# A change to a kernel

A Trainium2 kernel in Tile. Each change is traced through the code before it is run; then its result is given, and at the end why.

## The inputs

From the reference program:

~~~python
D_MODEL = 1024
BATCH = 1
SEQ = 512
DEPTH = 1
DEC_BATCH = 8
DEC_SEQ = 8
PAST_LEN = 4096
PAGE_SIZE = 128
N_META = 16
D_POOL = D_MODEL
POOL_WINDOWS = (2, 4, 8, 16)
N_POOL_GROUPS = len(POOL_WINDOWS)
POOL_GROUP_DIM = D_POOL // N_POOL_GROUPS
POOL_BUF = max(POOL_WINDOWS) - 1
D_INNER = 2 * D_MODEL
SSD_HEAD_DIM = 64
SSD_HEADS = D_INNER // SSD_HEAD_DIM
SSD_GROUPS = 4
HEADS_PER_GROUP = SSD_HEADS // SSD_GROUPS
D_STATE = 128
CONV_WIDTH = 4
CONV_DIM = D_INNER + 2 * SSD_GROUPS * D_STATE
CHUNK = 128
D_FF = 2816
FFN_CONV_WIDTH = 3
EPS = 1e-6
OFF_U = 0
OFF_Z = OFF_U + D_POOL
OFF_XBC = OFF_Z + D_INNER
OFF_DT = OFF_XBC + CONV_DIM
OFF_GA = OFF_DT + SSD_HEADS
OFF_GB = OFF_GA + D_MODEL
D_IN_TOTAL = OFF_GB + D_MODEL
kernel_name = 'hybrid_pool_ssd_convffn_step'
_first_inputs = setup_inputs
_narrow_inputs = setup_inputs
~~~

The reference program's inputs, by name, type and shape:

~~~text
x_prompt: float32 [1, 512, 1024]
x_sample: float32 [8, 8, 1024]
state_pool: float32 [1, 8, 15, 1024]
state_conv: float32 [1, 8, 3, 3072]
state_ssm: float32 [1, 8, 32, 64, 128]
state_ffn: float32 [1, 8, 2, 5632]
meta_tokens: float32 [16, 1024]
norm1_w: float32 [1, 1024]
w_in: float32 [1, 1024, 8224]
pool_w: float32 [1, 4, 256, 256]
pool_scale: float32 [1, 1024]
w_pool_out: float32 [1, 1024, 1024]
conv_w: float32 [1, 4, 3072]
conv_b: float32 [1, 3072]
dt_bias: float32 [1, 32]
a_log: float32 [1, 32]
d_skip: float32 [1, 32]
ssd_norm_w: float32 [1, 2048]
w_ssd_out: float32 [1, 2048, 1024]
w_o: float32 [1, 1024, 1024]
norm2_w: float32 [1, 1024]
w_up: float32 [1, 1024, 5632]
ffn_conv_w: float32 [1, 3, 5632]
ffn_conv_b: float32 [1, 5632]
w_down: float32 [1, 2816, 1024]
final_norm_w: float32 [1024]
~~~

## The kernel

This version passes the check below. Parts that the changes do not touch are left out, as marked.

~~~python
from contextlib import ExitStack
import concourse.bass as bass
import concourse.tile as tile
from concourse import mybir
from concourse.masks import make_identity
from concourse._compat import with_exitstack
F32 = mybir.dt.float32
F32R = mybir.dt.float32r
AF = mybir.ActivationFunctionType
ALU = mybir.AluOpType
NMETA, NP, NB, NJ = 16, 512, 8, 8
LP = NMETA + NP
NS = NB * NJ
T = LP + NS
A0 = 14
NA = T - A0
NY = T - NMETA
DM = 1024
KD = DM // 128
OFF_Z, OFF_X, OFF_B, OFF_C, OFF_DT, OFF_GA, OFF_GB = 1024, 3072, 5120, 5632, 6144, 6176, 7200
DFF = 2816
NF = DFF // 128
EPS = 1e-6
FULL = ((0, 296), (296, 592))
ALIVE = ((14, 304), (304, 592))
WBUFS = 2
PXB = 5
GHALF = ((0, 288), (288, 576))
CHUNKS = ((0, 128), (128, 128), (256, 128), (384, 128), (512, 80))
@with_exitstack
def hybrid_step(
    ctx: ExitStack,
    tc: tile.TileContext,
    x_prompt, x_sample, state_pool, state_conv, state_ssm, state_ffn, meta_tokens,
    norm1_w, w_in, pool_w, pool_scale, w_pool_out, conv_w, conv_b, dt_bias, a_log, d_skip,
    ssd_norm_w, w_ssd_out, w_o, norm2_w, w_up, ffn_conv_w, ffn_conv_b, w_down, final_norm_w,
    o_yp, o_ys, o_pp, o_pc, o_ph, o_pf, o_sp, o_sc, o_sh, o_sf,
):
    nc = tc.nc
    V, S, G, PE, DMA = nc.vector, nc.scalar, nc.gpsimd, nc.tensor, nc.sync
    cp = ctx.enter_context(tc.tile_pool(name="cp", bufs=1))
    wp = ctx.enter_context(tc.tile_pool(name="wp", bufs=1))
    ep = ctx.enter_context(tc.tile_pool(name="ep", bufs=1))
    sp = ctx.enter_context(tc.tile_pool(name="sp", bufs=1))
    pp = ctx.enter_context(tc.tile_pool(name="pp", bufs=1, space=bass.MemoryType.PSUM))
    dp = ctx.enter_context(tc.tile_pool(name="dp", bufs=1, space=bass.MemoryType.DRAM))
    count = [0]
    def nm(s):
        count[0] += 1
        return f"{s}{count[0]}"
    def slot(shape, dt=F32):
        return sp.tile(shape, dt, tag="T", bufs=9, name=nm("t"))
    def big(shape, dt=F32):
        return sp.tile(shape, dt, tag="S", bufs=20, name=nm("s"))
    def ext_tile(w=728):
        return ep.tile([128, w], F32, tag="ext", bufs=3, name=nm("ext"))
    def acc_tile(shape=(128, 620)):
        return ep.tile(list(shape), F32, tag="acc", bufs=3, name=nm("acc"))
    def tmp_tile(shape=(128, 512)):
        return ep.tile(list(shape), F32, tag="tmp", bufs=3, name=nm("tmp"))
    def mm_tile():
        return pp.tile([128, 512], F32, tag="mm", bufs=8 - PXB, name=nm("mm"))
    def px_tile():
        return pp.tile([128, 512], F32, tag="px", bufs=PXB, name=nm("px"))
    def f(ap):
        return ap.bitcast(F32)
    raws = {}
    def load_w(src, k0, kb, cols):
        key = (id(src), k0, kb, cols)
        if key not in raws:
            n = sum(w for _, w in cols)
            wr = wp.tile([128, 2048], F32, tag="wr", bufs=2, name=nm("wr"))[:, :kb * n].rearrange("p (k c) -> p k c", k=kb)
            o = 0
            for c, w in cols:
                DMA.dma_start(
                    out=wr[:, :, o:o + w],
                    in_=src[k0 * 128:(k0 + kb) * 128, c:c + w].rearrange("(k p) c -> p k c", p=128),
                )
                o += w
            if len(raws) == 2:
                del raws[next(iter(raws))]
            raws[key] = wr
        return raws[key]
    def split_w(wr, kb, n, spare=None):
        if spare:
            both = spare([128, 4, 128], F32R)
            wh, wl = both[:, 0:2, :], both[:, 2:4, :]
        else:
            wh = wp.tile([128, 8, 128], F32R, tag="wh", bufs=WBUFS, name=nm("wh"))
            wl = wp.tile([128, 8, 128], F32R, tag="wl", bufs=WBUFS, name=nm("wl"))
        S.activation(wh[:, :kb, :n], wr, AF.Copy)
        V.tensor_tensor(wl[:, :kb, :n], wr, f(wh[:, :kb, :n]), ALU.subtract)
        return wh, wl
    def mm3(o, w, k, m, act, a, b, first, last):
        (wh, wl), (hi, lo) = w, act
        PE.matmul(o, wl[:, k, :m], hi[:, a:b], start=first, stop=False)
        PE.matmul(o, wh[:, k, :m], hi[:, a:b], start=False, stop=False)
        PE.matmul(o, wh[:, k, :m], lo[:, a:b], start=False, stop=last)
    pend, due = [], []
    class Unit:
        def __init__(self, raw, at, kbs, acts, halves, post, n=128):
            self.raw, self.at, self.kbs, self.acts, self.halves, self.post, self.n = raw, at, kbs, acts, halves, post, n
            self.ws, self.k_outer, self.new, self.late, self.spare = None, False, mm_tile, False, big
            self.mate, self.mates = None, False
        def split(self):
            if self.ws is None:
                wr = self.raw() if callable(self.raw) else load_w(*self.raw)
                self.ws, k0 = [], 0
                for kb in self.kbs:
                    w = split_w(wr[:, k0:k0 + kb, self.at:self.at + self.n], kb, self.n, self.spare if kb == 2 else None)
                    self.ws += [(w, k) for k in range(kb)]
                    k0 += kb
                self.pss = []
        def product(self, halves=None, piece=None):
            acts, K = self.acts(), len(self.ws)
            if halves is None:
                halves = self.halves
            if not piece:
                self.pss += [self.new() for _ in halves]
            pss = self.pss[-len(halves):]
            cuts = [1] * K if self.k_outer else self.kbs
            k0 = 0
            if piece is not None:
                k0, cuts = sum(cuts[:piece]), cuts[piece:piece + 1]
            for kb in cuts:
                for (a, b), ps in zip(halves, pss):
                    for k in range(k0, k0 + kb):
                        w, i = self.ws[k]
                        mm3(ps[:self.n, :b - a], w, i, self.n, acts[k], a, b, k == 0, k == K - 1)
                k0 += kb
        def finish(self):
            for fn in due:
                fn()
            due.clear()
            now = pend[:]
            pend.clear()
            if self.late:
                due.append(lambda: self.post(self.pss))
            else:
                self.post(self.pss)
            due[:0] = [fn() for fn in now]
    def run(seq, nxt_units=()):
        units = [x for x in seq if isinstance(x, Unit)] + list(nxt_units)[:2]
        for u in units[:2]:
            u.split()
        i = 2
        for x in seq:
            if isinstance(x, Unit):
                if x.mate:
                    x.product(piece=0)
                    x.mate.product(piece=0)
                    x.product(piece=1)
                elif x.mates:
                    x.product(piece=1)
                else:
                    x.product()
                x.finish()
                if i < len(units):
                    units[i].split()
                i += 1
            else:
                x()
    def weave(units, steps):
        out, done = [], 0
        for i, u in enumerate(units):
            out.append(u)
            upto = (len(steps) * (i + 1)) // len(units)
            out += steps[done:upto]
            done = upto
        return out + steps[done:]
    def pairs(n, dt, new=big):
        return [new([128, 2, T], dt) for _ in range(n // 2)]
    def blk(tiles, k):
        return tiles[k // 2][:, k % 2, :]
    def inv_root(v4, tmp, out):
        S.activation(tmp, v4, AF.Sqrt)
        V.reciprocal(out, tmp)
        V.tensor_tensor(out, out, v4, ALU.mult)
        V.tensor_tensor(out, out, tmp, ALU.add)
        V.reciprocal(out, out)
    def load_x(c):
        xt = slot([128, DM])
        if c == 0:
            DMA.dma_start(out=xt[0:16, :], in_=meta_tokens[:, :])
            DMA.dma_start(out=xt[16:128, :], in_=x_prompt[0, 0:112, :])
        elif c < 4:
            DMA.dma_start(out=xt, in_=x_prompt[0, 128 * c - 16:128 * c + 112, :])
        else:
            DMA.dma_start(out=xt[0:16, :], in_=x_prompt[0, 496:512, :])
            DMA.dma_start(out=xt[16:80, :], in_=x_sample.rearrange("b j d -> (b j) d"))
        return xt
    n1r = slot([1, DM])
    DMA.dma_start(out=n1r, in_=norm1_w[0:1, :])
    xts = [load_x(0)]
    n1b = slot([128, DM])
    xts += [load_x(c) for c in range(1, 5)]
    ident = cp.tile([128, 128], F32, name="ident")
    make_identity(nc, ident)
    ones = cp.tile([128, 128], F32, name="ones")
    V.memset(ones, 1.0)
    eps4 = cp.tile([128, 2], F32, name="eps4")
    V.memset(eps4, EPS / 4)
    S.activation(eps4[:, 1:2], eps4[:, 0:1], AF.Sqrt)
    hnh, hnl = pairs(KD, F32R), pairs(KD, F32R)
    nv = cp.tile([128, 3, 8], F32, name="nv")
    POOLED, xin = (2, 4), list(xts)
    def tile_sq(c):
        q = CHUNKS[c][1]
        v, tmp = (nv[:q, i, c:c + 1] for i in range(2))
        S.activation(big([128, DM])[:q, :], xin[c][:q, :], AF.Square, accum_out=v)
        S.activation(tmp, v, AF.Sqrt, scale=0.25 / DM, bias=eps4[:q, 0:1])
    def tile_root(c):
        q = CHUNKS[c][1]
        v, tmp, r = (nv[:q, i, c:c + 1] for i in range(3))
        V.tensor_scalar(v, v, 0.25 / DM, EPS / 4, op0=ALU.mult, op1=ALU.add)
        V.reciprocal(r, tmp)
        V.scalar_tensor_tensor(r, r, v, tmp, op0=ALU.mult, op1=ALU.add)
        V.reciprocal(r, r)
    def tile_weight(c):
        q = CHUNKS[c][1]
        xw = big([128, DM])
        G.tensor_tensor(xw[:q, :], xts[c][:q, :], n1b[:q, :], ALU.mult)
        xts[c] = xw
    def tile_norm(c):
        q = CHUNKS[c][1]
        xt, r = xts[c][:q, :], nv[:q, 2, c:c + 1]
        if c in POOLED:
            S.activation(xt, xt, AF.Copy, scale=r)
        else:
            V.scalar_tensor_tensor(xt, xt, r, n1b[:q, :], op0=ALU.mult, op1=ALU.mult)
    turned = {}
    def tile_turn(c):
        q = CHUNKS[c][1]
        turned[c] = []
        for h in range(4):
            ps = px_tile().rearrange("p (k t) -> p k t", k=4)
            turned[c].append(ps)
            for k in range(2):
                PE.transpose(ps[:, k, :q], xts[c][:q, (2 * h + k) * 128:(2 * h + k + 1) * 128], ident[:q, :q])
    def tile_split(c):
        t0, q = CHUNKS[c]
        for h, ps in enumerate(turned[c]):
            hi, lo = hnh[h][:, :, t0:t0 + q], hnl[h][:, :, t0:t0 + q]
            S.activation(hi, ps[:, 0:2, :q], AF.Copy)
            V.tensor_tensor(lo, ps[:, 0:2, :q], f(hi), ALU.subtract)
    def spread_w():
        for u in range(2):
            ps = mm_tile()
            PE.matmul(ps, ones[0:1, :], n1r[:, 512 * u:512 * u + 512], start=True, stop=True)
            V.tensor_copy(n1b[:, 512 * u:512 * u + 512], ps)
    def warm_up(n):
        ps = mm_tile()
        for _ in range(n):
            PE.matmul(ps[:, 0:128], ones, ones, start=True, stop=True)
    hn = [(blk(hnh, k), blk(hnl, k)) for k in range(KD)]
    def in_units(cols, halves, post, n=128):
        out = []
        for i, c in enumerate(cols):
            if i % 2 == 0:
                two = cols[i:i + 2]
                if len(two) == 2 and two[1] == two[0] + 128:
                    load = ((two[0], 256),)
                else:
                    load = tuple((x, n) for x in two)
            out.append(Unit((w_in_m, 0, KD, load), 128 * (i % 2), [KD], lambda: hn, halves,
                            lambda pss, i=i: post(i, pss), n))
        return out
    def mat_units(src, k0, kbs, wide, acts, halves, post):
        out = []
        for m in range(KD):
            out.append(Unit((src, k0, sum(kbs), ((128 * wide * (m // wide), 128 * wide),)), 128 * (m % wide), kbs,
                            acts, halves, lambda pss, m=m: post(m, pss)))
        return out
    w_in_m, w_po_m, w_so_m, w_o_m, w_up_m, w_dn_m = (w[0] for w in (w_in, w_pool_out, w_ssd_out, w_o, w_up, w_down))
    plT = slot([128, 8, 124])
    prm = cp.tile([128, 8, 4], F32, name="prm")
    scT = cp.tile([128, 24, 29], F32, tag="feat", name="scT")
    rows = []
    def load_params():
        DMA.dma_start(out=o_sp[0, :, 0:7, :], in_=state_pool[0, :, 8:15, :])
        r = big([124, DM])
        DMA.dma_start(out=r[0:120, :], in_=state_pool[0].rearrange("b r c -> (b r) c"))
        DMA.dma_start(out=r[120:121, :], in_=pool_scale[0:1, :])
        DMA.dma_start(out=r[121:122, :], in_=norm2_w[0:1, :])
        DMA.dma_start(out=r[122:124, :], in_=ssd_norm_w[0].rearrange("(r c) -> r c", r=2))
        rows.append(r)
        for q in range(3):
            r = big([29, DM])
            cs = slice(q * DM, (q + 1) * DM)
            DMA.dma_start(out=r[0:24, :], in_=state_conv[0].rearrange("b r c -> (b r) c")[:, cs])
            DMA.dma_start(out=r[24:28, :], in_=conv_w[0, :, cs])
            DMA.dma_start(out=r[28:29, :], in_=conv_b[0:1, cs])
            rows.append(r)
    def params():
        for h in range(2):
            ps = px_tile()[:, :4 * 124].rearrange("p (k r) -> p k r", k=4)
            for k in range(4):
                PE.transpose(ps[:, k, :], rows[0][:, (4 * h + k) * 128:(4 * h + k + 1) * 128], ident[:124, :124])
            S.activation(plT[:, 4 * h:4 * h + 4, :], ps, AF.Copy)
        G.tensor_copy(prm, plT[:, :, 120:124])
        for q in range(3):
            ps = px_tile()[:, :8 * 29].rearrange("p (k r) -> p k r", k=8)
            for k in range(8):
                PE.transpose(ps[:, k, :], rows[1 + q][:, k * 128:(k + 1) * 128], ident[:29, :29])
            S.activation(scT[:, 8 * q:8 * q + 8, :], ps, AF.Copy)
        G.tensor_scalar(scT[:, :, 24:29], scT[:, :, 24:29], 0.5, None, op0=ALU.mult)
    def pscale(k):
        return prm[:, k, 0:1]
    def n2w(k):
        return prm[:, k, 1:2]
    def ssdw(k):
        return prm[:, k % 8, 2 + k // 8:3 + k // 8]
    WD = 224
    TAIL = slice(128, WD)
    hv = cp.tile([32, 2], F32, name="hv")
    for i, src in enumerate((dt_bias, d_skip)):
        DMA.dma_start(out=hv[:, i:i + 1], in_=src[0].rearrange("(h o) -> h o", o=1))
    al = cp.tile([128, 1], F32, name="al")
    for c in range(4):
        DMA.dma_start(out=al[32 * c:32 * c + 32, :], in_=a_log[0].rearrange("(h o) -> h o", o=1))
    cumD = dp.tile([4, 32, 128], F32, name="cumD")
    cumDt = dp.tile([32, 96], F32, name="cumDt")
    ecumD = dp.tile([4, 32, 128], F32, name="ecumD")
    ecumDt = dp.tile([32, 96], F32, name="ecumDt")
    TK = cp.tile([128, 3, 160], F32, name="TK")
    ecp = cp.tile([128, 2, 32], F32, name="ecp")
    spr = cp.tile([128, 304], F32, name="spr")
    el = spr[:, 0:160]
    elS = spr[:, 160:288].rearrange("p (b k) -> p b k", b=8)
    Dq = spr[:, 288:304]
    dd = {}
    def dt_post(i, pss):
        wa, wb = slot([128, 4, WD + 1]), slot([128, 4, WD + 1])
        xb, e, s, s2 = (wa[:, i, :WD] for i in range(4))
        G.memset(xb, 0.0)
        G.tensor_scalar(wa[:, 1, WD:WD + 1], al, -1.0, None, op0=ALU.mult)
        p0, p1 = pss
        for c in range(5):
            o = xb[32 * c:32 * c + 32, 0:128] if c < 4 else xb[0:32, TAIL]
            ps = p0[:32, 128 * c:128 * c + 128] if c < 2 else p1[:32, 128 * c - 256:128 * c - 128] if c < 4 else p1[:32, 240:336]
            V.tensor_scalar(o, ps, hv[:, 0:1], None, op0=ALU.add)
        S.activation(e, xb, AF.Abs)
        ea = wa[:, 1, :]
        S.activation(ea, ea, AF.Exp, scale=-1.0)
        dd.update(wa=wa, wb=wb)
    def dt_chain():
        wa, wb = dd["wa"], dd["wb"]
        xb, e, s, s2 = (wa[:, i, :WD] for i in range(4))
        V.tensor_scalar(s, e, 2.0, None, op0=ALU.add)
        V.reciprocal(s, s)
        V.tensor_tensor(s, s, e, ALU.mult)
        V.tensor_tensor(s2, s, s, ALU.mult)
        p = e
        V.tensor_scalar(p, s2, 1.0 / 15, None, op0=ALU.mult)
        for d in (13, 11, 9, 7, 5, 3):
            V.scalar_tensor_tensor(p, p, 1.0 / d, s2, op0=ALU.add, op1=ALU.mult)
        V.scalar_tensor_tensor(p, p, 1.0, s, op0=ALU.add, op1=ALU.mult)
        V.tensor_scalar(xb, xb, 0.0, None, op0=ALU.max)
        dt, da, cum, ecum = (wb[:, i, :WD] for i in range(4))
        V.scalar_tensor_tensor(dt, p, 2.0, xb, op0=ALU.mult, op1=ALU.add)
# ... lines 361 to 378 left out
        V.tensor_tensor(dtw, dtw, dt, ALU.mult)
        for d, dtl, src in ((cumD, cumDt, cum), (ecumD, ecumDt, ecum)):
            S.dma_start(out=d.rearrange("c h t -> (c h) t"), in_=src[:, 0:128])
            S.dma_start(out=dtl[:, :], in_=src[0:32, TAIL])
        dd.update(dt=dt, cum=cum, ecum=ecum, dtw=dtw)
    def dt_spread():
        dt, cum, ecum, dtw = dd["dt"], dd["cum"], dd["ecum"], dd["dtw"]
        i32 = ident[:32, :32]
        pa, pb = px_tile(), px_tile()
        for i, src in enumerate((cum, dt, dtw)):
            PE.transpose(pa[:, 128 * i:128 * i + 128], src[:, 0:128], ident)
            PE.transpose(pb[:96, 32 * i:32 * i + 32], src[0:32, TAIL], i32)
        S.activation(TK[:, :, 0:128], pa[:, 0:384].rearrange("p (i r) -> p i r", i=3), AF.Copy)
        S.activation(TK[:96, :, 128:160], pb[:96, 0:96].rearrange("p (i r) -> p i r", i=3), AF.Copy)
# ... lines 393 to 397 left out
        G.tensor_copy(ecpad[:, :, :, 0:8], ecum[0:32, 160:WD].rearrange("h (u b j) -> h u b j", u=2, b=4))
        pc = px_tile()
        for u in range(2):
            PE.transpose(pc[:, 32 * u:32 * u + 32], scr[:32, 128 * u:128 * u + 128], i32)
        S.activation(ecp, pc[:, 0:64].rearrange("p (u h) -> p u h", u=2), AF.Copy)
        V.tensor_reduce(par, i32.rearrange("p (k e) -> p e k", e=2), axis=mybir.AxisListType.X, op=ALU.add)
        V.tensor_reduce(half, i32.rearrange("p (k e) -> p k e", e=2), axis=mybir.AxisListType.X, op=ALU.add)
        V.tensor_copy(scr[:32, 256:384].rearrange("p (e k) -> p e k", e=2), par.unsqueeze(2).to_broadcast([32, 2, 64]))
        G.tensor_scalar(dg, ident, ecum[:, 127:128], None, op0=ALU.mult)
# ... lines 407 to 410 left out
        )
        G.tensor_scalar(hrow[:, 160:176], half, hv[:, 1:2], None, op0=ALU.mult)
        pd = px_tile()
        PE.matmul(pd[:, 0:128], ones, dg, start=True, stop=True)
        PE.matmul(pd[:, 128:160], ones[:32, :], hrow[:, 0:32], start=True, stop=True)
        PE.matmul(pd[:, 160:304], scr[:32, 256:384], hrow[:, 32:176], start=True, stop=True)
        S.activation(spr, pd[:, :304], AF.Copy)
    cm = cp.tile([128, 128], F32, name="cm")
    G.memset(cm, 1.0)
    G.affine_select(out=cm, in_=cm, pattern=[[1, 128]], compare_op=ALU.is_ge, fill=0.0, base=0, channel_multiplier=-1)
    tm = cp.tile([96, 96], F32, name="tm")
    G.memset(tm, 1.0)
    G.affine_select(out=tm, in_=tm, pattern=[[1, 96]], compare_op=ALU.is_ge, fill=0.0, base=0, channel_multiplier=-1)
    G.affine_select(out=tm[:, 32:96], in_=tm[:, 32:96], pattern=[[-8, 8], [0, 8]], compare_op=ALU.is_ge, fill=0.0,
                    base=-32, channel_multiplier=1)
    bm = cp.tile([96, 4], F32, name="bm")
    b0 = bm[0:32, :]
    G.memset(b0, 1.0)
    G.affine_select(out=b0, in_=b0, pattern=[[-8, 4]], compare_op=ALU.is_ge, fill=0.0, base=0, channel_multiplier=1)
    G.affine_select(out=b0, in_=b0, pattern=[[8, 4]], compare_op=ALU.is_ge, fill=0.0, base=7, channel_multiplier=-1)
# ... lines 431 to 434 left out
    SEG = 15 + NJ
    W = 15 + LP + NB * SEG
    def u_post(k, pss, halves=FULL):
        p0, p1 = pss
        ext = ext_tile(W + 1)
        smp = ext[:, 15 + LP:W].rearrange("p (b r) -> p b r", b=NB)
        G.memset(ext[:, 0:15], 0.0)
        G.tensor_copy(smp[:, :, 0:15], plT[:, k, 0:120].rearrange("p (b r) -> p b r", b=NB))
        m = halves[0][1]
        S.activation(ext[:, 15:15 + m], p0[:, :m], AF.Copy)
        S.activation(ext[:, 15 + m:543], p1[:, :LP - m], AF.Copy)
        S.activation(smp[:, :, 15:23], p1[:, LP - m:T - m].rearrange("p (b j) -> p b j", b=NB), AF.Copy)
        G.tensor_copy(un[:, k, 0:15], ext[:, 528:543])
        G.tensor_copy(un[:, k, 15:79].rearrange("p (b j) -> p b j", b=NB), smp[:, :, 15:23])
        if k % 2 == 0:
            dh.extend(pairs(2, F32R))
            dl.extend(pairs(2, F32R))
        g = k // 2
        win = 2 << g
        cur, step = ext, 1
        while step < win:
            nxt = ext_tile(W + 1)
            lo = 2 * step - 1
            V.tensor_tensor(nxt[:, lo:W], cur[:, lo:W], cur[:, lo - step:W - step], ALU.add)
            cur, step = nxt, 2 * step
        d = acc_tile()
        V.scalar_tensor_tensor(d[:, A0:LP], cur[:, 15 + A0:15 + LP], 1.0 / win, ext[:, 15 + A0:15 + LP],
                               op0=ALU.mult, op1=ALU.subtract)
        V.scalar_tensor_tensor(
            d[:, LP:T].rearrange("p (b j) -> p b j", b=NB),
            cur[:, 15 + LP:W].rearrange("p (b r) -> p b r", b=NB)[:, :, 15:23], 1.0 / win, smp[:, :, 15:23],
            op0=ALU.mult, op1=ALU.subtract)
        if win == 16:
            V.scalar_tensor_tensor(d[:, 14:15], cur[:, 29:30], 1.0 / 15, ext[:, 29:30], op0=ALU.mult, op1=ALU.subtract)
        S.activation(blk(dh, k)[:, A0:T], d[:, A0:T], AF.Copy)
        V.tensor_tensor(blk(dl, k)[:, A0:T], d[:, A0:T], f(blk(dh, k)[:, A0:T]), ALU.subtract)
    def u_state():
        urow = slot([79, DM])
        for h in range(2):
            ps = px_tile()
            for k in range(4):
                PE.transpose(ps[:79, 128 * k:128 * k + 128], un[:, 4 * h + k, :], ident)
            S.activation(urow[:, 512 * h:512 * h + 512], ps[:79, :], AF.Copy)
        DMA.dma_start(out=o_pp[0, 0], in_=urow[0:15, :])
        for b in range(NB):
            DMA.dma_start(out=o_sp[0, b, 7:15, :], in_=urow[15 + 8 * b:23 + 8 * b, :])
    def pool_post(m, pss):
        if m % 2 == 0:
            plh.extend(pairs(2, F32R))
            pll.extend(pairs(2, F32R))
        for (a, b), ps in zip(ALIVE, pss):
            hi, lo = blk(plh, m)[:, a:b], blk(pll, m)[:, a:b]
            S.activation(hi, ps[:, :b - a], AF.Copy, scale=pscale(m))
            V.scalar_tensor_tensor(lo, ps[:, :b - a], pscale(m), f(hi), op0=ALU.mult, op1=ALU.subtract)
    pool_m = []
    def pool_load():
        for i in range(2):
            t = slot([128, 2, 2, 256])
            for e in range(2):
                DMA.dma_start(out=t[:, e], in_=pool_w[0, 2 * i + e].rearrange("(k p) c -> p k c", p=128))
            pool_m.append(t)
    pool_units = [
        Unit(lambda m=m: pool_m[m // 4][:, m // 2 % 2], 128 * (m % 2), [2],
             lambda g=m // 2: [(blk(dh, 2 * g + i), blk(dl, 2 * g + i)) for i in range(2)], ALIVE,
             lambda pss, m=m: pool_post(m, pss))
        for m in range(KD)
    ]
    for u in pool_units:
        u.spare = slot
    mAD = dp.tile([KD, 128, NA], F32, name="mAD")
    gAD = dp.tile([KD, 128, NA], F32, name="gAD")
    tbD = dp.tile([KD, 128, NA], F32, name="tbD")
    def ga_post(m, pss):
        t = acc_tile()
        for (a, b), ps in zip(ALIVE, pss):
            S.activation(t[:, a - A0:b - A0], ps[:, :b - a], AF.Tanh, scale=0.5)
        DMA.dma_start(out=gAD[m], in_=t[:, :NA])
    def a_post(m, pss):
        t = ext_tile()
        DMA.dma_start(out=t[:, :NA], in_=gAD[m])
        for (a, b), ps in zip(ALIVE, pss):
            v = t[:, a - A0:b - A0]
            V.scalar_tensor_tensor(v, v, 1.0, ps[:, :b - a], op0=ALU.add, op1=ALU.mult)
        DMA.dma_start(out=mAD[m], in_=t[:, :NA])
    def gb_post(m, pss):
        t = acc_tile()
        for (a, b), ps in zip(ALIVE, pss):
            S.activation(t[:, a - A0:b - A0], ps[:, :b - a], AF.Tanh, scale=0.5)
        DMA.dma_start(out=tbD[m], in_=t[:, :NA])
    ncv = []
    xs, bcs = [], []
    def rows_at(dst, R, K, n, kb):
        k0 = kb - kb % n
        m = min(n, K - k0)
        return dst[:, R * k0 + kb - k0:R * (k0 + m):m].rearrange("p (i r) -> p i r", i=9)
    def conv_unit(kb, pss, dst):
# ... lines 531 to 538 left out
        if not ncv:
            ncv.append(big([128, 27 * 24]))
        G.tensor_copy(rows_at(ncv[0], 27, 24, 4, kb),
                      ext[:, 528:627].rearrange("p (i r) -> p i r", i=9)[:, :, 0:3])
# ... lines 543 to 554 left out
    def conv_post(g, i, pss):
        if i == 0:
            bcs.append(big([128, 2, T]))
        if i == 2:
            xs.extend(pairs(4, F32))
        kb = (16 + g, 20 + g, 4 * g, 4 * g + 1, 4 * g + 2, 4 * g + 3)[i]
        conv_unit(kb, pss, bcs[g][:, i, :] if i < 2 else blk(xs, 4 * g + i - 2))
    def conv_units(g):
        cols = [OFF_B + 128 * g, OFF_C + 128 * g] + [OFF_X + 128 * (4 * g + i) for i in range(4)]
        return in_units(cols, FULL, lambda i, pss: conv_post(g, i, pss))
    def rows_out(src, R, K, n, outs):
        for i, k0 in enumerate(range(0, K, n)):
            m = min(n, K - k0)
            if i % 4 == 0:
                ps, rw = px_tile(), slot([R * n, 4, 128])
            cs = slice(128 * (i % 4), 128 * (i % 4) + 128)
            PE.transpose(ps[:R * m, cs], src[:, R * k0:R * (k0 + m)], ident)
            S.activation(rw[:R * m, i % 4], ps[:R * m, cs], AF.Copy)
            for r0, r, out in outs:
                DMA.dma_start(out=out[:, 128 * k0:128 * (k0 + m)].rearrange("r (k c) -> r k c", c=128),
                              in_=rw[r0 * m:(r0 + r) * m, i % 4])
    def conv_states():
        rows_out(ncv[0], 27, 24, 4, ((0, 3, o_pc[0, 0]), (3, 24, o_sc[0].rearrange("b r c -> (b r) c"))))
    def rows_of(state, b, hs):
        return state[0, b, hs].rearrange("h p n -> (h p) n").rearrange("(j q) n -> q j n", q=128)
    def ssd_steps(g):
        hs = slice(8 * g, 8 * g + 8)
        st = {}
        def bt(i):
            return bcs[g][:, i, :]
        def x_(j):
            return blk(xs, 4 * g + j)
        def x2_(i):
            return xs[2 * g + i]
        def begin():
            st["hT"] = cp.tile([128, 512], F32, tag="hT", bufs=2, name=nm("hT"))
        def local(c):
            t0, q = (LP - 32, 96) if c == 4 else CHUNKS[c]
            ts_ = slice(t0, t0 + q)
            B, C = bt(0), bt(1)
            seg = slot([128, 8, 128])
            sg = seg[:q, :, :q]
            src = cumDt[hs, :] if c == 4 else cumD[c, hs, :]
            DMA.dma_start(out=sg, in_=src.unsqueeze(0).to_broadcast([q, 8, q]))
            sums_ = TK[:q, 0, 32 * c + 8 * g:32 * c + 8 * g + 8]
            V.tensor_tensor(sg, sg, sums_.unsqueeze(2).to_broadcast([q, 8, q]), ALU.max)
            for h in range(8):
                S.activation(seg[:q, h, :q], seg[:q, h, :q], AF.Exp, scale=-1.0, bias=sums_[:, h:h + 1])
            psc = px_tile()
            PE.matmul(psc[:q, 0:q], B[:, ts_], C[:, ts_], start=True, stop=True)
            PE.transpose(psc[:q, 128:256], B[:, ts_], ident)
# ... lines 606 to 609 left out
            xb = ep.tile([96, 640], F32, tag="xb", bufs=1, name=nm("xb")) if c == 4 else xp[:, 512:1152]
            S.activation(xb[:q, 512:640], psc[:q, 128:256], AF.Copy)
            psx = px_tile()
            for j in range(4):
                PE.transpose(psx[:q, 128 * j:128 * j + 128], x_(j)[:, ts_], ident)
            for i, o in enumerate((xp[:q, 0:512], xb[:q, 0:512])):
                V.tensor_tensor(o.rearrange("p (h d) -> p h d", h=8), psx[:q, :].rearrange("p (h d) -> p h d", h=8),
                                TK[:q, i + 1, 32 * c + 8 * g:32 * c + 8 * g + 8].unsqueeze(2).to_broadcast([q, 8, 64]),
                                ALU.mult)
            st[c] = seg, xp, xb
        def inside(c):
            t0, q = (LP - 32, 96) if c == 4 else CHUNKS[c]
            seg, xp, _ = st[c]
            skip = LP - 16 - t0 if c == 4 else 0
            psy = px_tile().rearrange("p (j t) -> p j t", j=4)
            for j in range(4):
                for e_ in range(2):
# ... lines 627 to 632 left out
        def decays(c):
            nt = 16 if c == 4 else 128
            ecb = slot([128, 4, 128])
            src = (ecumDt[hs, 16:32] if c == 4 else ecumD[c, hs, :]).rearrange("(j e) t -> e j t", e=2)
            for e_ in range(2):
                DMA.dma_start(out=ecb[64 * e_:64 * e_ + 64, :, :nt], in_=src[e_:e_ + 1].to_broadcast([64, 4, nt]))
            return ecb
        def carry(c):
            t0, nt = (LP - 16, 16) if c == 4 else (CHUNKS[c][0], 128)
            hT = st["hT"]
            if c:
                psi = px_tile().rearrange("p (j t) -> p j t", j=4)
                for j in range(4):
                    PE.matmul(psi[:, j, :nt], hT[:, 128 * j:128 * j + 128], bt(1)[:, t0:t0 + nt], start=True, stop=True)
            psS = px_tile()
            xb = st.pop(c)[2]
            if c == 4:
                Bq = ep.tile([96, 128], F32, tag="b3", bufs=1, name=nm("b3"))
# ... lines 651 to 666 left out
        def sample_turn(u):
# ... lines 668 to 675 left out
            for b in range(4):
                psT = px_tile()
                for j in range(4):
                    PE.transpose(psT[:, 128 * j:128 * j + 128], h0s[b // 2][:, b % 2, j, :], ident)
                st["turned"] = S.activation(st["hS"][b // 2][:, b % 2, :], psT, AF.Copy)
        def sample_in(u):
            if u == 0:
                Cp = ep.tile([128, NB, 32], F32, tag="Cp", bufs=1, name=nm("Cp"))
# ... lines 684 to 686 left out
            hS = st.pop("hS")
            psI = px_tile()
            for b in range(4):
                mm = PE.matmul(psI[32 * b:32 * b + 32, :], st["Cp"][:, 4 * u + b, :], hS[b // 2][:, b % 2, :], start=True, stop=True)
                tc.add_manual_dep(mm.ins, st["turned"].ins.name,
                                  mybir.DependencyInfo(mybir.DependencyClass.NoSync, mybir.DependencyReason.DATA),
                                  reason="the four stay together")
            t = tmp_tile()
            V.tensor_tensor(t.rearrange("p (h d) -> p h d", h=8), psI.rearrange("p (h d) -> p h d", h=8),
                            ecp[:, u, hs].unsqueeze(2).to_broadcast([128, 8, 64]), ALU.mult)
            psU = px_tile()
            for j in range(4):
                PE.transpose(psU[:, 128 * j:128 * j + 128], t[:, 128 * j:128 * j + 128], ident)
# ... lines 700 to 702 left out
        def sample_x(u):
            xb = st[4][2][32 + 32 * u:64 + 32 * u, :]
            XB = slot([96, 2, 512], F32R)
# ... lines 706 to 708 left out
            b3 = ep.tile([96, 128], F32R, tag="b3", bufs=1, name=nm("b3"))
# ... lines 710 to 716 left out
        def sample_out(u):
            h0s, XB = st["h0"], st["XB"]
            for j in range(4):
                psN = px_tile()
                PE.matmul(psN, XB[:, 0, 128 * j:128 * j + 128], XB[:, 1, :], start=True, stop=True)
                for i in range(2):
                    v = h0s[i][:, :, j, :]
                    for b in range(2):
                        S.activation(v[:, b], v[:, b], AF.Copy, scale=elS[:, 4 * u + 2 * i + b, 4 * g + j:4 * g + j + 1])
                    V.tensor_tensor(v, v, psN[:, 256 * i:256 * i + 256].rearrange("p (b n) -> p b n", b=2), ALU.add)
            for b in range(4):
                DMA.dma_start(out=rows_of(o_sh, 4 * u + b, hs), in_=h0s[b // 2][:, b % 2])
        def end():
            psH = px_tile()
            for j in range(4):
                PE.transpose(psH[:, 128 * j:128 * j + 128], st["hT"][:, 128 * j:128 * j + 128], ident)
            hO = tmp_tile()
            S.activation(hO, psH, AF.Copy)
            DMA.dma_start(out=rows_of(o_ph, 0, hs), in_=hO.rearrange("q (j n) -> q j n", j=4))
        def go(fn, *a):
            return lambda: fn(*a)
        def ahead(c):
            st["e", c] = decays(c)
# ... lines 740 to 751 left out
    def rnorm(sq, n, use):
        ps = px_tile()
        for c, a in enumerate(NC5):
            PE.matmul(ps[:116, c:c + 1], sq[:, a:a + 116], ones[:, 0:1], start=True, stop=True)
        w = ep.tile([116, 3, 8], F32, tag="rn", bufs=1, name=nm("rn"))
# ... lines 757 to 759 left out
        def spread():
            pa, pb = px_tile(), px_tile()
            for c in range(5):
                o = pb[:, 0:116] if c == 4 else pa[:, 116 * c:116 * c + 116]
                PE.transpose(o, r[:, c:c + 1].to_broadcast([116, 128]), ident[:116, :116])
            use(pa[:, 0:464], 0, 464)
            use(pb[:, 2:116], 464, NA)
        return spread
    sums = {}
    def square_sum(key, src):
        if key not in sums:
            sums[key] = ep.tile([128, NA], F32, tag="sqs", bufs=1, name=nm("sqs"))
            S.activation(sums[key], src, AF.Square)
        else:
            t = acc_tile()
            S.activation(t[:, :NA], src, AF.Square)
            G.tensor_tensor(sums[key], sums[key], t[:, :NA], ALU.add)
    yn = []
    def z_post(k, pss):
        v = blk(xs, k)
        t = acc_tile()
        for (a, b), ps in zip(ALIVE, pss):
            w = t[:, a - A0:b - A0]
            S.activation(w, ps[:, :b - a], AF.Tanh, scale=0.5)
            V.scalar_tensor_tensor(w, w, 1.0, ps[:, :b - a], op0=ALU.add, op1=ALU.mult)
        V.scalar_tensor_tensor(v[:, A0:T], t[:, :NA], 0.5, v[:, A0:T], op0=ALU.mult, op1=ALU.mult)
        square_sum(k // 4, v[:, A0:T])
        if k % 4 == 3:
            pend.append(lambda: y_norm(k // 4))
    def y_norm(g):
        def use(r, a, b):
            for i in range(4 * g, 4 * g + 4):
                w = blk(xs, i)[:, A0 + a:A0 + b]
                V.scalar_tensor_tensor(w, w, ssdw(i), r, op0=ALU.mult, op1=ALU.mult)
        return rnorm(sums[g], 512, use)
    def y_split(g):
        yh, yl = pairs(4, F32R), pairs(4, F32R, slot)
        for i in range(4):
            w = blk(xs, 4 * g + i)[:, A0:T]
            hi, lo = blk(yh, i)[:, A0:T], blk(yl, i)[:, A0:T]
            S.activation(hi, w, AF.Copy)
            V.tensor_tensor(lo, w, f(hi), ALU.subtract)
            yn.append((blk(yh, i), blk(yl, i)))
    EARLY = ((0, 256), (256, 592))
    WARM = 6
    dt_unit = in_units([OFF_DT], EARLY, dt_post, 32)[0]
    u_units = in_units([128 * i for i in range(8)], FULL, u_post)
    for u in u_units[0:2]:
        u.raw = w_in_m, 0, KD, ((u.raw[3][0][0] + u.at, 128),)
        u.at = 0
    u_units[0].post = lambda pss: u_post(0, pss, EARLY)
    G_ = [conv_units(g) for g in range(4)]
    a_units = mat_units(w_po_m, 0, [8], 2, lambda: [(blk(plh, k), blk(pll, k)) for k in range(KD)], ALIVE, a_post)
    ga = in_units([OFF_GA + 128 * i for i in range(8)], ALIVE, ga_post)
    gb = in_units([OFF_GB + 128 * i for i in range(8)], ALIVE, gb_post)
    z = in_units([OFF_Z + 128 * i for i in range(16)], ALIVE, z_post)
    first = [dt_unit, u_units[0]]
    with tc.manual_schedule():
        warm_up(3)
        spread_w()
        warm_up(WARM)
        tile_sq(0)
        tile_root(0)
        tile_norm(0)
        tile_sq(1)
        tile_turn(0)
        tile_weight(2)
        tile_root(1)
        tile_norm(1)
        tile_sq(2)
        tile_split(0)
        tile_turn(1)
        tile_root(2)
        tile_sq(3)
        first[0].split()
        tile_split(1)
        tile_norm(2)
        tile_weight(4)
        tile_root(3)
        first[0].new = first[1].new = mm_tile
        first[0].product(EARLY[0:1])
        tile_turn(2)
        first[1].split()
        load_params()
        tile_norm(3)
        tile_sq(4)
        tile_split(2)
        tile_turn(3)
        first[1].product(EARLY[0:1])
        tile_root(4)
        tile_split(3)
        tile_norm(4)
        tile_turn(4)
        tile_split(4)
        first[0].new = first[1].new = px_tile
        first[0].product(EARLY[1:2])
        u_units[1].split()
        first[1].product(EARLY[1:2])
    dt_unit.finish()
    params()
    u_units[0].finish()
    def mix(a, b):
        out = sorted([((i + 0.5) / len(a), 0, x) for i, x in enumerate(a)] + [((i + 0.5) / len(b), 1, x) for i, x in enumerate(b)],
                     key=lambda t: t[:2])
        return [x for _, _, x in out]
    seq = u_units[1:2] + [dt_chain] + u_units[2:5] + [dt_spread] + u_units[5:6] + [pool_load] + u_units[6:] + G_[0][:2] + [u_state] + mix(ga, pool_units) + G_[0][2:]
    seq += weave(a_units + G_[1], ssd_steps(0))
    seq += weave(mix(G_[2], z[0:4]), ssd_steps(1))
    seq += weave(mix(G_[3], z[4:8]), ssd_steps(2))
    seq += weave([*gb[:2], *z[8:12], *gb[2:5]], ssd_steps(3))
    seq += [lambda: conv_states(), z[12], z[13], lambda: y_split(0), z[14], lambda: y_split(1), z[15], lambda: y_split(2),
            gb[5], gb[6], gb[7], lambda: y_split(3)]
    mh, ml = [], []
    def merge_post(m, pss):
        if m % 2 == 0:
            mh.extend(pairs(2, F32R))
            ml.extend(pairs(2, F32R))
        mA, tb = ext_tile(), acc_tile()
        DMA.dma_start(out=mA[:, :NA], in_=mAD[m])
        DMA.dma_start(out=tb[:, :NA], in_=tbD[m])
        for (a, b), ps in zip(ALIVE, pss):
            v = tb[:, a - A0:b - A0]
            hi, lo = blk(mh, m)[:, a:b], blk(ml, m)[:, a:b]
            V.scalar_tensor_tensor(v, v, 1.0, ps[:, :b - a], op0=ALU.add, op1=ALU.mult)
            V.tensor_tensor(v, v, mA[:, a - A0:b - A0], ALU.add)
            S.activation(hi, v, AF.Copy)
            V.tensor_tensor(lo, v, f(hi), ALU.subtract)
    ffT = cp.tile([128, 44, 20], F32, tag="feat", name="ffT")
    def ff_params():
        for q in range(6):
            n = min(8, 44 - 8 * q)
            rows = big([20, DM])
            cs = slice(q * DM, q * DM + 128 * n)
            DMA.dma_start(out=rows[0:16, :128 * n], in_=state_ffn[0].rearrange("b r c -> (b r) c")[:, cs])
            DMA.dma_start(out=rows[16:19, :128 * n], in_=ffn_conv_w[0, :, cs])
            DMA.dma_start(out=rows[19:20, :128 * n], in_=ffn_conv_b[0:1, cs])
            ps = px_tile()[:, :160].rearrange("p (k r) -> p k r", k=8)
            for k in range(n):
                PE.transpose(ps[:, k, :], rows[:, 128 * k:128 * k + 128], ident[:20, :20])
            S.activation(ffT[:, 8 * q:8 * q + n, :], ps[:, :n, :], AF.Copy)
        G.tensor_scalar(ffT[:, 0:NF, 16:20], ffT[:, 0:NF, 16:20], 0.5, None, op0=ALU.mult)
    merge = mat_units(w_so_m, 0, [8, 8], 1, lambda: yn, ALIVE, merge_post)
    run(seq, merge)
    x2 = pairs(KD, F32, slot)
    x2h, x2l, xr = [], [], []
    xTs = []
    def x_turn(m):
        xT = acc_tile()
        pa, pb = px_tile(), px_tile()
        for c, (t0, q) in enumerate(CHUNKS):
            o = pb[:, :q] if c == 4 else pa[:, t0:t0 + q]
            PE.transpose(o, xr[c][:q, 128 * m:128 * m + 128], ident[:q, :q])
        S.activation(xT[:, 0:512], pa, AF.Copy)
        S.activation(xT[:, 512:592], pb[:, :80], AF.Copy)
        xTs.append(xT)
    def o_post(m, pss):
# ... lines 916 to 926 left out
        if m + 1 < KD:
            x_turn(m + 1)
    o_units = mat_units(w_o_m, 0, [8], 2, lambda: [(blk(mh, k), blk(ml, k)) for k in range(KD)], ALIVE, o_post)
    o_units[0].k_outer = True
    run(merge[:2] + [ff_params] + merge[2:] + [lambda: xr.extend(load_x(c) for c in range(5))], o_units)
    x2s = []
    def x2_norm():
        return rnorm(sums["n2"], DM, lambda r, a, b: S.activation(rs2[:, a:b], r, AF.Copy))
    nff, rs2 = slot([128, 18 * 44]), slot([128, NA])
    LF = LP - A0
    WF = LF + 8 * NB
# ... lines 938 to 955 left out
    def parts(ap):
        return ap[:, 0:NP], ap[:, 514:594].rearrange("p (b r) -> p b r", b=NB)[:, :, 0:8]
    gates = {}
    gh, gl = [], []
    def gate_post(j, pss):
        ext, acc, w = ffn_conv(j, pss)
        S.activation(ext[:, 0:w], acc[:, 0:w], AF.Tanh)
        V.scalar_tensor_tensor(ext[:, 0:w], ext[:, 0:w], 1.0, acc[:, 0:w], op0=ALU.add, op1=ALU.mult)
        gates[j] = ext
# ... lines 965 to 977 left out
    def ff_units(j0, nj):
        out = []
        for j in range(j0, j0 + nj):
            for o, post in ((0, gate_post), (NF, val_post)):
                c = 128 * (o + j - j % 2)
                out.append(Unit((w_up_m, 0, KD, ((c, 256),)), 128 * (j % 2), [KD], lambda: x2s, ALIVE,
                                lambda pss, j=j, post=post: post(j, pss)))
        return out
    def ff_states():
        rows_out(nff, 18, 44, 7, ((0, 2, o_pf[0, 0]), (2, 16, o_sf[0].rearrange("b r c -> (b r) c"))))
    fwb, yts = [], {}
    ssq = cp.tile([128, 5, 8], F32, name="ssq")
    G.memset(ssq, 1.0)
    LAST = ((0, 320), (320, 576))
    TILES = (((0, 128), (128, 128), (256, 64)), ((320, 128), (448, 128)))
    def down_post(m, halves, pss):
        v = blk(x2, m)
        for (a, b), ps in zip(halves, pss):
            o = v[:, NMETA + a:NMETA + b]
            V.tensor_tensor(o, o, ps[:, :b - a], ALU.add)
    def out_begin():
        fwb.append(big([128, DM]))
        DMA.dma_start(out=fwb[0], in_=final_norm_w.unsqueeze(0).to_broadcast([128, DM]))
    def out_block(h, m):
        v = blk(x2, m)
        ms = slice(128 * m, 128 * m + 128)
        if m == 0:
            yts[h] = [big([128, DM]) for _ in TILES[h]]
        for i, (t, n) in enumerate(TILES[h]):
            ps = px_tile()[:n, :128]
            PE.transpose(ps, v[:, NMETA + t:NMETA + t + n], ident)
            junk = tmp_tile()
            S.activation(junk[:n, :128], ps, AF.Square, accum_out=ssq[:n, 3 * h + i, m:m + 1])
            V.tensor_tensor(yts[h][i][:n, ms], ps, fwb[0][:n, ms], ALU.mult)
    rf = cp.tile([128, 3, 8], F32, name="rf")
    def out_half(h):
        cs = slice(3 * h, 3 * h + len(TILES[h]))
        v, tmp, r = (rf[:, i, cs] for i in range(3))
        V.tensor_reduce(v, ssq[:, cs, :], axis=mybir.AxisListType.X, op=ALU.add)
        V.tensor_scalar(v, v, 0.25 / DM, EPS / 4, op0=ALU.mult, op1=ALU.add)
        inv_root(v, tmp, r)
        for i, (t, n) in enumerate(TILES[h]):
            r = rf[:n, 2, 3 * h + i:3 * h + i + 1]
            for u in range(2):
# ... lines 1022 to 1032 left out
    def down_units(j0, kbs, halves):
        return mat_units(w_dn_m, j0, kbs, 1, lambda: [(blk(gh, j0 + k), blk(gl, j0 + k)) for k in range(sum(kbs))], halves,
                         lambda m, pss: down_post(m, halves, pss))
    up = ff_units(0, 12)
    x_turn(0)
    run(o_units, up)
    x2s += [(blk(x2h, k), blk(x2l, k)) for k in range(KD)]
    pend.append(x2_norm)
    up[0].late, up[1].new, up[0].k_outer = True, px_tile, True
    down0 = down_units(0, [6, 6], GHALF)
    last = down_units(12, [8, 2], LAST)
    last[0].mate, last[1].mates, last[1].new = last[1], True, px_tile
    seq = up + down0 + ff_units(12, 10) + [out_begin, last[0]]
    for m in range(1, 6):
        seq += [last[m], *([ff_states] if m == 2 else []), lambda m=m: out_block(0, m - 1), lambda m=m: out_block(1, m - 1)]
    run(seq, last[6:])
    S.activation(eps4[:, 1:2], ssq[:, 0, 0:1], AF.Sqrt)
    last[7].split()
    for h in range(2):
        for m in (6, 7):
            u = last[m]
            u.product(LAST[h:h + 1])
            down_post(m, LAST[h:h + 1], u.pss[h:])
            if m == 7:
                out_block(h, 6)
                out_block(h, 7)
                out_half(h)
            elif h == 0:
                out_block(0, 5)
                out_block(1, 5)
_INS = ['x_prompt', 'x_sample', 'state_pool', 'state_conv', 'state_ssm', 'state_ffn', 'meta_tokens', 'norm1_w', 'w_in',
        'pool_w', 'pool_scale', 'w_pool_out', 'conv_w', 'conv_b', 'dt_bias', 'a_log', 'd_skip', 'ssd_norm_w', 'w_ssd_out',
        'w_o', 'norm2_w', 'w_up', 'ffn_conv_w', 'ffn_conv_b', 'w_down', 'final_norm_w']
_OUTS = [(1, 512, 1024), (8, 8, 1024), (1, 1, 15, 1024), (1, 1, 3, 3072), (1, 1, 32, 64, 128), (1, 1, 2, 5632),
         (1, 8, 15, 1024), (1, 8, 3, 3072), (1, 8, 32, 64, 128), (1, 8, 2, 5632)]
def kernel(**inputs):
# ... lines 1069 to 1073 left out
    for name in _INS:
        a = _np.ascontiguousarray(inputs[name])
        arrays[f"in_{name}_dram"] = a
        args.append(nc.dram_tensor(f"in_{name}_dram", a.shape, mybir.dt.from_np(a.dtype), kind="ExternalInput").ap())
    for i, shape in enumerate(_OUTS):
        args.append(nc.dram_tensor(f"out_{i}_dram", shape, F32, kind="ExternalOutput").ap())
# ... lines 1080 to 1084 left out
~~~

## The check

Each version is built for the chip and then run in the instruction-level simulator with its race detector on. The run must end, and the outputs must be finite and agree with the reference within bounds. A version can fail by a data race, a semaphore race, a deadlock, NaN or inf, wrong values, a read of memory that it has not written, or a refusal by the build. The simulator fills memory that was never written with NaN and refuses most reads of bytes that still belong to an earlier tile. Tile gives a tile its slot at its first write; tiles of one tag take their slots in the order in which the code first writes them, while other ready work may be reordered; a deadlock over slots is found when the kernel is built. The race detector takes semaphore waits and drains, with what follows from them, as order. Queue order serves between TensorE's matmuls and transposes, except in the row-tile case below; on another engine it does not order a compute instruction's write after an earlier compute instruction's read, whatever the distance. It also counts as data races, when nothing orders them, two engines on one PSUM bank and 32-partition quadrant, reads included; two matmuls from different row tiles of one tiling mode into one bank and quadrant; and two Pool instructions in which different Q7 cores both read or both write the same 16 partitions, the cores being counted from each operand's start partition. A wait on an engine's compute instruction covers its earlier compute instructions. Most reads of SBUF or PSUM bytes last written under another tensor's name are refused, padding included.

## Change 1, to the kernel above

~~~diff
--- before.py
+++ after.py
@@ -219,7 +219,10 @@
     def tile_weight(c):
         q = CHUNKS[c][1]
         xw = big([128, DM])
-        G.tensor_tensor(xw[:q, :], xts[c][:q, :], n1b[:q, :], ALU.mult)
+        mul = G.tensor_tensor(xw[:q, :], xts[c][:q, :], n1b[:q, :], ALU.mult)
+        tc.add_manual_dep(mul.ins, done[1].ins.name,
+                          mybir.DependencyInfo(mybir.DependencyClass.Sync, mybir.DependencyReason.DATA),
+                          reason="it would hold up VectorE")
         xts[c] = xw
     def tile_norm(c):
         q = CHUNKS[c][1]
@@ -227,8 +230,8 @@
         if c in POOLED:
             S.activation(xt, xt, AF.Copy, scale=r)
         else:
-            V.scalar_tensor_tensor(xt, xt, r, n1b[:q, :], op0=ALU.mult, op1=ALU.mult)
-    turned = {}
+            done[c] = V.scalar_tensor_tensor(xt, xt, r, n1b[:q, :], op0=ALU.mult, op1=ALU.mult)
+    turned, done = {}, {}
     def tile_turn(c):
         q = CHUNKS[c][1]
         turned[c] = []
@@ -313,11 +316,12 @@
     WD = 224
     TAIL = slice(128, WD)
     hv = cp.tile([32, 2], F32, name="hv")
-    for i, src in enumerate((dt_bias, d_skip)):
-        DMA.dma_start(out=hv[:, i:i + 1], in_=src[0].rearrange("(h o) -> h o", o=1))
     al = cp.tile([128, 1], F32, name="al")
-    for c in range(4):
-        DMA.dma_start(out=al[32 * c:32 * c + 32, :], in_=a_log[0].rearrange("(h o) -> h o", o=1))
+    def load_heads():
+        for i, src in enumerate((dt_bias, d_skip)):
+            DMA.dma_start(out=hv[:, i:i + 1], in_=src[0].rearrange("(h o) -> h o", o=1))
+        for c in range(4):
+            DMA.dma_start(out=al[32 * c:32 * c + 32, :], in_=a_log[0].rearrange("(h o) -> h o", o=1))
     cumD = dp.tile([4, 32, 128], F32, name="cumD")
     cumDt = dp.tile([32, 96], F32, name="cumDt")
     ecumD = dp.tile([4, 32, 128], F32, name="ecumD")
@@ -813,7 +817,8 @@
     ga = in_units([OFF_GA + 128 * i for i in range(8)], ALIVE, ga_post)
     gb = in_units([OFF_GB + 128 * i for i in range(8)], ALIVE, gb_post)
     z = in_units([OFF_Z + 128 * i for i in range(16)], ALIVE, z_post)
-    first = [dt_unit, u_units[0]]
+    u_units[1].post = lambda pss: u_post(1, pss, EARLY)
+    first = [dt_unit, u_units[0], u_units[1]]
     with tc.manual_schedule():
         warm_up(3)
         spread_w()
@@ -823,46 +828,55 @@
         tile_norm(0)
         tile_sq(1)
         tile_turn(0)
-        tile_weight(2)
+        warm_up(3)
         tile_root(1)
         tile_norm(1)
+        tile_weight(2)
+        tile_split(0)
         tile_sq(2)
-        tile_split(0)
         tile_turn(1)
-        tile_root(2)
-        tile_sq(3)
+        warm_up(3)
         first[0].split()
         tile_split(1)
+        tile_root(2)
         tile_norm(2)
         tile_weight(4)
+        for u in first:
+            u.new = mm_tile
+        first[0].product(EARLY[0:1])
+        first[1].split()
+        tile_sq(3)
+        load_heads()
+        tile_turn(2)
+        first[1].product(EARLY[0:1])
         tile_root(3)
-        first[0].new = first[1].new = mm_tile
-        first[0].product(EARLY[0:1])
-        tile_turn(2)
-        first[1].split()
+        tile_split(2)
+        tile_norm(3)
         load_params()
-        tile_norm(3)
+        first[2].split()
+        tile_turn(3)
         tile_sq(4)
-        tile_split(2)
-        tile_turn(3)
-        first[1].product(EARLY[0:1])
         tile_root(4)
+        first[2].product(EARLY[0:1])
+        tile_norm(4)
         tile_split(3)
-        tile_norm(4)
         tile_turn(4)
         tile_split(4)
-        first[0].new = first[1].new = px_tile
+        for u in first:
+            u.new = px_tile
         first[0].product(EARLY[1:2])
-        u_units[1].split()
         first[1].product(EARLY[1:2])
+        u_units[2].split()
+        first[2].product(EARLY[1:2])
     dt_unit.finish()
     params()
     u_units[0].finish()
+    u_units[1].finish()
     def mix(a, b):
         out = sorted([((i + 0.5) / len(a), 0, x) for i, x in enumerate(a)] + [((i + 0.5) / len(b), 1, x) for i, x in enumerate(b)],
                      key=lambda t: t[:2])
         return [x for _, _, x in out]
-    seq = u_units[1:2] + [dt_chain] + u_units[2:5] + [dt_spread] + u_units[5:6] + [pool_load] + u_units[6:] + G_[0][:2] + [u_state] + mix(ga, pool_units) + G_[0][2:]
+    seq = u_units[2:3] + [dt_chain] + u_units[3:5] + [dt_spread] + u_units[5:6] + [pool_load] + u_units[6:] + G_[0][:2] + [u_state] + mix(ga, pool_units) + G_[0][2:]
     seq += weave(a_units + G_[1], ssd_steps(0))
     seq += weave(mix(G_[2], z[0:4]), ssd_steps(1))
     seq += weave(mix(G_[3], z[4:8]), ssd_steps(2))
~~~

### Trace

1. The diff, hunk by hunk.
- Hunk 1: the GpSimd multiply in `tile_weight` gets a Sync dependency on `done[1]`; it touches `xw` (tag S), `xts[c]`, `n1b`.
- Hunk 2: `tile_norm` stores its VectorE instruction in `done[c]`; `done` is a new dict.
- Hunk 3: the six DMAs into `hv` and `al` move into `load_heads`.
- Hunk 4: `u_units[1]` gets the `EARLY` post and joins `first`. The `manual_schedule` block is reordered, with two more `warm_up(3)` (tag mm), a third early product (mm), a third late product (px), `first[2].split()` in mid-block and `u_units[2].split()` near its end (tags wr, wh, wl). `u_units[1].finish()` is added, and `seq` starts at `u_units[2]`.

2. `done[1]`. Is it set before use? `POOLED` is (2, 4), so `tile_norm(1)` takes the `else` branch and fills `done[1]`. The block runs `tile_norm(1)`, then `tile_weight(2)`, later `tile_weight(4)`. The edge points back to an earlier instruction that needs nothing from `xw`, so it adds no cycle. The `done` in `weave` is local to that function.

3. `hv` and `al`. The printed readers are `dt_post` (`al`, `hv[:, 0:1]`) and `dt_spread` (`hv[:, 1:2]`). `load_heads()` sits inside the block; `dt_unit.finish()` follows the block. Four DMAs of 32 partitions cover all 128 of `al`, and two columns cover `hv`. Parts of `dt_chain` and `dt_spread` are left out; both are traced after the block. Both tiles are written under their own names first.

4. Per-chunk order sq, root, norm, turn, split.
- c=2: `tile_weight(2)`, `tile_sq(2)` on `xin[2]`, `tile_root(2)`, `tile_norm(2)` on `xw`, `tile_turn(2)`, `tile_split(2)`.
- c=3: sq, root, norm, turn, split, in that order.
- c=4: weight, sq, root, norm, turn, split.
Early products read columns 0:256, written by `tile_split(0)` and `tile_split(1)`, both before `first[0].product(EARLY[0:1])`. Late products read 256:592, which `tile_split(2)`, `(3)` and `(4)` write before them in the code. No column is read unwritten.

5. Shapes in `u_post(1, pss, EARLY)`. `m` = 256. `ext[:, 15:271]` takes `p0[:, :256]`. `ext[:, 271:543]` takes `p1[:, :272]`, 272 columns each side. The samples take `p1[:, 272:336]`, 64 = 8 × 8. The late matmul writes 336 columns of a 512-column tile. `self.pss` holds the mm tile, then the px tile. `blk(dh, 1)` is in the pair that `u_post(0)` creates, and `u_units[0].finish()` runs first.

6. Tag mm, `bufs` = 8 − 5 = 3. Order: warm-up, two in `spread_w`, three more warm-ups, then one tile for each unit of `first`. The warm-up tiles have only TensorE writers, with `start=True`, and free once their matmuls end. The three unit tiles stay until the `finish` calls: three tiles in three slots. The next mm tile is `u_units[2]`'s, after those calls. It fits exactly.

7. Tag px, 5 slots. Each `tile_turn` takes 4 and its `tile_split` frees them. `tile_split(0)` precedes `tile_turn(1)`, and the same holds for 1→2, 2→3 and 3→4 (`tile_split(3)` just before `tile_turn(4)`). The late products then hold 3. `dt_unit.finish()` frees one; `params()` cycles 5 tiles through the other 3 slots, each freed by its `S.activation`. No stall is permanent here.

8. Tag wr, 2 slots. Loads: dt, u0, u1, then `((256, 256),)` for u2 and u3. Each is read only by `split_w`. The u1 load needs the dt slot, freed by `first[0].split()`. The cache `raws` drops dt, then u0, and still holds the u2/u3 key when `run` splits u3. The u2 load waits for `first[1].split()`, which is earlier.

9. Tag S, 20 slots: 8 for `hnh`/`hnl`, 5 Square outputs, 2 `xw`, 4 `rows`, 19 in all within the block. No pool grows, since no `bufs` value, tag or tile shape changes.

10. Tags wh and wl. `WBUFS = 2` is not in the diff. All these units have `kbs` = `[KD]`, so `kb` = 8 and `self.spare if kb == 2 else None` gives None. Each split therefore takes `wp.tile([128, 8, 128], F32R, tag="wh", bufs=WBUFS, ...)` and the same for wl.
- Tile 1: `first[0].split()`; last reader `first[0].product(EARLY[1:2])`.
- Tile 2: `first[1].split()`; last reader `first[1].product(EARLY[1:2])`.
- Tile 3: `first[2].split()`; first write `S.activation(wh[:, :kb, :n], wr, AF.Copy)`.
In the passing version the third split, `u_units[1].split()`, stood after `first[0].product(EARLY[1:2])`, so a slot was free for it. It now stands before `tile_turn(3)`. Can tile 3 get a slot at that place? Both slots are live until late products that are eight or more calls further down.

11. Following that wait along the written order.
- ScalarE: the `wh` copy of `first[2].split()` waits for tile 1 or 2 to be released. Behind it stand `tile_sq(4)`, `tile_norm(4)`, and the `hi` copies of `tile_split(3)` and `tile_split(4)`.
- VectorE: the `wl` subtract reads that `wh` and needs its own slot; behind it stand `tile_root(4)` and the `lo` writes of chunks 3 and 4.
- TensorE: `first[2].product(EARLY[0:1])` reads tile 3 and stands before `tile_turn(4)` and both releasing products.
The release needs `first[0].product(EARLY[1:2])`, which reads `hi[:, 256:592]`, of which 384:592 come from those later ScalarE copies. The Trainium skill, "PSUM — Partial Sum Buffer", states that the ScalarE and VectorE queues are strict FIFO and that matmuls start and complete in program order. Once issued in this order, the copy waits on the product and the product waits on work queued behind the copy. A second loop closes on TensorE: the early product of `first[2]` needs tile 3, and tile 3 needs a matmul placed behind it.

12. Could reordering open the cycle? Tag order alone holds back later wh, wl and mm tiles, and the late products of `first[0]` need none of them. A free scheduler could thus postpone the third split. All these calls, however, lie inside `with tc.manual_schedule():`, whose interleaving is hand-written. How that block treats an instruction without a slot is the one open point. The passing block never had more than two weight tiles live, so it gives no evidence of such postponement.

13. The rest. `u_units[2].split()` follows `first[1].product(EARLY[1:2])`, which would free tile 2's slot. In `run`, u2's split is skipped through `self.ws`, and u3's waits on `first[2].product(EARLY[1:2])`, which is earlier. No operand of a new kind or memory appears, and no wait is removed by hand.

14. Weighing. Steps 2 to 9 and 13 close. Steps 10 and 11 show three live weight pairs against two slots, in a hand-ordered block where the releasing matmuls depend on instructions placed behind the blocked split. With the written order kept, this holds on every schedule, and a slot deadlock is found at build, before any simulated access could race or read stale bytes. A pass would need the block's order to be relaxed as in step 12. The forecast is a deadlock over the wh/wl slots at `first[2].split()`.

Verdict before the run: it deadlocks (chance of passing: 12 in 100).

### Result

The version deadlocked.

~~~text
DeadlockException: Deadlock detected!
Tile Cp520_4103 (needed by I-4104, InstMemset from kernel.py::688) is waiting for a slot of tag 'Cp' of pool 'ep' (bufs=1); all of that tag's slots are held by Cp355_2825.
Tile wh55_346 (needed by I-348, InstActivation from kernel.py::91) is waiting for a slot of tag 'wh' of pool 'wp' (bufs=2); all of that tag's slots are held by wh37_217, wh42_263.
Tile wr98_666 (needed by I-667, InstDMACopy from kernel.py::75) is waiting for a slot of tag 'wr' of pool 'wp' (bufs=2); all of that tag's slots are held by wr54_344, wr69_473.
If the tiles on a line above must be live at the same time, raise bufs= for their tag or give some of them another tag.
  line 1094, in kernel: with tile.TileContext(nc) as tc:
~~~

## Trying a fix

Steps 10 and 11 found this: wh55_346 is the third weight tile, from first[2].split(); wh37_217 and wh42_263 are the first two. The wr98 line follows from that split. The repair needs a third weight pair; two S slots supply it and keep the early product.

~~~diff
--- before.py
+++ after.py
@@ -83,5 +83,7 @@
         return raws[key]
     def split_w(wr, kb, n, spare=None):
-        if spare:
+        if spare and kb == 8:
+            wh, wl = spare([128, 8, 128], F32R), spare([128, 8, 128], F32R)
+        elif spare:
             both = spare([128, 4, 128], F32R)
             wh, wl = both[:, 0:2, :], both[:, 2:4, :]
@@ -102,5 +104,5 @@
             self.raw, self.at, self.kbs, self.acts, self.halves, self.post, self.n = raw, at, kbs, acts, halves, post, n
             self.ws, self.k_outer, self.new, self.late, self.spare = None, False, mm_tile, False, big
-            self.mate, self.mates = None, False
+            self.mate, self.mates, self.wide = None, False, False
         def split(self):
             if self.ws is None:
@@ -108,5 +110,5 @@
                 self.ws, k0 = [], 0
                 for kb in self.kbs:
-                    w = split_w(wr[:, k0:k0 + kb, self.at:self.at + self.n], kb, self.n, self.spare if kb == 2 else None)
+                    w = split_w(wr[:, k0:k0 + kb, self.at:self.at + self.n], kb, self.n, self.spare if kb == 2 or self.wide else None)
                     self.ws += [(w, k) for k in range(kb)]
                     k0 += kb
@@ -819,4 +821,5 @@
     z = in_units([OFF_Z + 128 * i for i in range(16)], ALIVE, z_post)
     u_units[1].post = lambda pss: u_post(1, pss, EARLY)
+    u_units[1].wide = True
     first = [dt_unit, u_units[0], u_units[1]]
     with tc.manual_schedule():
~~~

Only two wh/wl pairs are then live before the late products. Tag S takes 21 tiles in the block against 20 slots, but the Square outputs of earlier chunks are already dead, so the last one finds a slot. Each 4096-byte weight tile fits the 4736-byte S slot, so SBUF does not grow. The u2 split waits for a product written before it. What remains is a second fault hidden by the deadlock, in the left-out lines or the reordered block. Chance of passing: 85 in 100.

The patched version passed the check.

The patched version passes, though it was not run on a chip. This confirms that weights of `u_units[1]` in tag S end the deadlock; no run tested a hunk alone. The patch cures the fault and keeps the third early product. It gives up slack in tag S, whose last Square output now waits for a used slot. A third weight pair is not the only repair: moving the third split, and with it the third early product, behind `first[0].product(EARLY[1:2])` would also free a slot in time, but it gives up that product's early place and no run tested it.

## Why change 1 failed

The rule comes from the code and the message: live tiles of a tag cannot outnumber its `bufs`, and a release must not depend on work ordered behind the write that waits for it. Before the change, `u_units[1].split()` stood after `first[0].product(EARLY[1:2])`, the last reader of the first pair, so a slot was free. The message's `Cp` line is likely a further consequence.

On a chip. The build stops while the instructions are being ordered, so no program exists and nothing reaches a chip.

The trace in hindsight. The forecast was right; steps 10 and 11 decide the case and hold. The result settles step 12's doubt: the build did not postpone the third split. The message's `wr` wait is a consequence of the blocked split; the patched version leaves `wr` untouched and passes. Step 9 counts 19 tiles of tag S over the whole block, not 19 live at once. The patched version writes 21 and passes, since the Square outputs have no later reader and give their slots back.

To carry over. When a change adds a tile, moves its first write earlier or moves the last reader of another tile of its tag later in a hand-ordered block, count the tiles of that tag whose last reader is still ahead and compare with `bufs`. If the count, the new tile included, exceeds it, check whether those readers need work written behind the blocked write.
